# A change to a kernel

A Trainium2 kernel in Tile. Each change is traced through the code before it is run; then its result is given, and at the end why.

## The inputs

From the reference program:

~~~python
D_MODEL = 1024
BATCH = 1
SEQ = 256
DEPTH = 1
ATTN_HEAD_DIM = 128
ATTN_HEADS = D_MODEL // ATTN_HEAD_DIM
D_ATTN = ATTN_HEADS * ATTN_HEAD_DIM
MOBA_BLOCK = 256
MOBA_TOPK = 3
MOBA_QCHUNK = 8
SSM_HEAD_DIM = 64
D_SSM = D_MODEL
SSM_HEADS = D_SSM // SSM_HEAD_DIM
SSM_GROUPS = 2
SSM_STATE = 128
SSM_CONV = 4
SSM_CHUNK = 256
D_XBC = D_SSM + 2 * SSM_GROUPS * SSM_STATE
D_MIX = D_ATTN + D_SSM
D_IN = 3 * D_ATTN + D_SSM + D_XBC + SSM_HEADS
D_FF = ((8 * D_MODEL // 3) + 255) // 256 * 256
FFN_CONV = 3
N_MOD = 6
EPS = 1e-6
DT_MIN = 1e-3
DT_MAX = 1e-1
kernel_name = "hybrid_ssd_moba_convffn_adaln"
_drawn_inputs = setup_inputs
def setup_inputs(seed: int = 0) -> dict:
    key = jax.random.key(seed)
    ks = jax.random.split(key, 24)
    f32 = jnp.float32
    def nrm(k, shape, s):
        return jax.random.normal(k, shape, f32) * s
    def gain(k, shape):
        return 1.0 + 0.02 * jax.random.normal(k, shape, f32)
    dt0 = jnp.exp(jax.random.uniform(ks[10], (DEPTH, SSM_HEADS), f32)
                  * (math.log(DT_MAX) - math.log(DT_MIN)) + math.log(DT_MIN))
    return {
        "x": jax.random.normal(ks[0], (BATCH, SEQ, D_MODEL), f32),
        "c": jax.random.normal(ks[1], (BATCH, D_MODEL), f32),
        "w_ada": nrm(ks[2], (DEPTH, D_MODEL, N_MOD * D_MODEL), 0.5 * D_MODEL ** -0.5),
        "b_ada": nrm(ks[3], (DEPTH, N_MOD * D_MODEL), 0.02),
        "norm1_g": gain(ks[4], (DEPTH, D_MODEL)),
        "w_in": nrm(ks[5], (DEPTH, D_MODEL, D_IN), D_MODEL ** -0.5),
        "q_norm_g": gain(ks[6], (DEPTH, ATTN_HEAD_DIM)),
        "k_norm_g": gain(ks[7], (DEPTH, ATTN_HEAD_DIM)),
        "conv_ssm_w": nrm(ks[8], (DEPTH, SSM_CONV, D_XBC), SSM_CONV ** -0.5),
        "conv_ssm_b": nrm(ks[9], (DEPTH, D_XBC), 0.02),
        "dt_bias": dt0 + jnp.log(-jnp.expm1(-dt0)),
        "a_log": jnp.log(jax.random.uniform(ks[11], (DEPTH, SSM_HEADS), f32, minval=1.0, maxval=16.0)),
        "d_skip": gain(ks[12], (DEPTH, SSM_HEADS)),
        "ssm_norm_g": gain(ks[13], (DEPTH, D_SSM)),
        "attn_norm_g": gain(ks[14], (DEPTH, D_ATTN)),
        "w_out": nrm(ks[15], (DEPTH, D_MIX, D_MODEL), D_MIX ** -0.5),
        "norm2_g": gain(ks[16], (DEPTH, D_MODEL)),
        "w_up": nrm(ks[17], (DEPTH, D_MODEL, 2 * D_FF), D_MODEL ** -0.5),
        "conv_ffn_w": nrm(ks[18], (DEPTH, FFN_CONV, 2 * D_FF), FFN_CONV ** -0.5),
        "conv_ffn_b": nrm(ks[19], (DEPTH, 2 * D_FF), 0.02),
        "w_down": nrm(ks[20], (DEPTH, D_FF, D_MODEL), D_FF ** -0.5),
    }
def setup_inputs(seed=0):
    import zlib
    import numpy as np
    out = dict(_drawn_inputs(seed))
    spreads = {}
    factors = {'norm1_g': 8.0,
     'q_norm_g': 8.0,
     'k_norm_g': 8.0,
     'conv_ssm_b': 22.701,
     'd_skip': 64.0,
     'ssm_norm_g': 24.23,
     'attn_norm_g': 25.277,
     'norm2_g': 8.0,
     'conv_ffn_b': 8.0}
    for name, (base, spread) in spreads.items():
        noise = np.random.default_rng([zlib.crc32(name.encode()), seed]).standard_normal(out[name].shape)
        drawn = base * np.exp(spread * noise) if base else spread * noise
        out[name] = __import__('jax').numpy.asarray(drawn.astype(out[name].dtype))
    for name, factor in factors.items():
        out[name] = (out[name] * factor).astype(out[name].dtype)
    return out
~~~

## The kernel

This version passes the check below.

~~~python
from contextlib import ExitStack
import concourse.bass as bass
import concourse.tile as tile
from concourse import mybir
from concourse.masks import make_identity
from concourse._compat import with_exitstack
F32 = mybir.dt.float32
F32R = mybir.dt.float32r
AF = mybir.ActivationFunctionType
OP = mybir.AluOpType
AX = mybir.AxisListType
S = 256
D = 1024
KT = D // 128
NH = 8
SH = 16
D_FF = 2816
NF = D_FF // 128
EPS = 1e-6
LAG = 2
NEG = -1.0e30
SCALE = 128.0 ** -0.5
N_VEC = 48 + 8 + 12 * 4 + 12 + 8 * 2 + 8 + 8 + 44 * 3 + 44 + 1 + 2
V_BADA = 0
V_N1 = 48
V_N2 = 56
V_CW = 64
V_CB = 112
V_DSK = 124
V_SNG = 132
V_ANG = 140
V_FW = 148
V_FB = 280
V_QG = 324
V_KG = 325
V_DTB = 326
V_ALL = 327
@with_exitstack
def mixer_ffn(ctx: ExitStack, tc: tile.TileContext, xT_d, c_d, vec_d, alog_d, ada_d,
              win1_d, winz_d, winq_d, wout_d, wup_d, wdn_d, out_d):
    nc = tc.nc
    sb = ctx.enter_context(tc.tile_pool(name="sb", bufs=1))
    ps = ctx.enter_context(tc.tile_pool(name="ps", bufs=1, space=bass.MemoryType.PSUM))
    dr = ctx.enter_context(tc.tile_pool(name="dr", bufs=1, space=bass.MemoryType.DRAM))
    act, dve, pool, pe, sp = nc.scalar, nc.vector, nc.gpsimd, nc.tensor, nc.sync
    def T(shape, name, dt=F32, tag=None):
        return sb.tile(shape, dt, name=name, tag=tag or name)
    class Ring:
        def __init__(self, n, shape, name, dt=F32, tiles=None, tag=None):
            self.t = tiles or [T(shape, f"{name}{i}", dt, tag=f"{tag or name}{i}") for i in range(n)]
            self.i = -1
        def __call__(self):
            self.i += 1
            return self.t[self.i % len(self.t)]
    bank = [ps.tile([128, 512], F32, name=f"bank{i}") for i in range(8)]
    RAW, HL, ADA, LA = 5, 6, 3, 3
    raw_r = Ring(RAW, [128, 1024], "raw")
    hi_r = Ring(HL, [128, 1024], "whi", F32R)
    lo_r = Ring(HL, [128, 1024], "wlo", F32R)
    ada_r = Ring(ADA, [128, 1024], "ada")
    chunks = []
    for kt in range(KT):
        chunks.append((win1_d[kt, :, 0:1024], 1024))
        chunks.append((win1_d[kt, :, 1024:1936], 912))
    chunks += [(winz_d[i], 1024) for i in range(5)]
    chunks += [(winq_d[i], 1024) for i in range(24)]
    chunks += [(wout_d[i], 1024) for i in range(16)]
    for i in range(NF + LAG):
        if i < NF:
            chunks.append((wup_d[i], 1024))
            chunks.append((wup_d[NF + i], 1024))
        if i >= LAG:
            chunks.append((wdn_d[i - LAG], 1024))
    NCHUNK = len(chunks)
    items = []
    for kt in range(KT):
        items += [("a", 2 * kt), ("a", 2 * kt + 1), ("w", 2 * kt), ("w", 2 * kt + 1)]
    na = 16
    for i in range(16, NCHUNK):
        items.append(("w", i))
        if 23 <= i and na < 40 or i >= 72 and i % 3 == 0 and na < 48:
            items.append(("a", na))
            na += 1
    st = {"item": 0, "split": 0, "get": 0, "afree": 0}
    raws, adas, ready = {}, {}, {}
    def advance():
        while st["item"] < len(items):
            kind, i = items[st["item"]]
            if kind == "w":
                if i >= st["split"] + RAW:
                    return
                ap, n = chunks[i]
                t = raw_r()
                sp.dma_start(t[:, :n], ap)
                raws[i] = (t, n)
            else:
                if i >= st["afree"] + ADA:
                    return
                t = ada_r()
                sp.dma_start(t, ada_d[i])
                adas[i] = t
            st["item"] += 1
    def split():
        i = st["split"]
        t, w = raws.pop(i)
        hi, lo = hi_r(), lo_r()
        act.activation(hi[:, :w], t[:, :w], AF.Copy)
        dve.tensor_tensor(lo[:, :w], t[:, :w], hi[:, :w].bitcast(F32), op=OP.subtract)
        ready[i] = (hi, lo)
        st["split"] += 1
        advance()
    def prep(la=LA):
        while st["split"] < min(st["get"] + 1 + la, NCHUNK):
            split()
    def get(la=LA):
        prep(la)
        i = st["get"]
        st["get"] += 1
        return ready.pop(i)
    cb = T([128, 1024], "cb")
    vec = T([128, V_ALL], "vec")
    alog = T([128, SH], "alog")
    xT = T([128, KT, S], "xT")
    sp.dma_start(cb, bass.AP(tensor=c_d.tensor, offset=c_d.offset, ap=[[0, 128], [1, D]]))
    act.dma_start(vec, vec_d)
    act.dma_start(alog, bass.AP(tensor=alog_d.tensor, offset=alog_d.offset, ap=[[0, 128], [1, SH]]))
    sp.dma_start(xT[:, 0:4], xT_d[:, 0:4])
    sp.dma_start(xT[:, 4:8], xT_d[:, 4:8])
    advance()
    epsc = T([128, 1], "epsc")
    pool.memset(epsc, EPS)
    ident = T([128, 128], "ident")
    make_identity(nc, ident)
    ones = T([128, 128], "ones")
    pool.memset(ones, 1.0)
    tri = T([128, 384], "tri")
    pool.memset(tri, 1.0)
    for o in (0, 256):
        pool.affine_select(out=tri[:, o:o + 128], in_=tri[:, o:o + 128], compare_op=OP.is_ge, fill=0.0,
                           base=0, pattern=[[1, 128]], channel_multiplier=-1)
    mask = T([128, 128], "mask")
    pool.memset(mask, 0.0)
    pool.affine_select(out=mask, in_=mask, compare_op=OP.is_ge, fill=NEG, base=0,
                       pattern=[[-1, 128]], channel_multiplier=1)
    mod = T([128, 48], "mod")
    junk = T([128, 1024], "junk", mybir.dt.bfloat16)
    sc = cb
    act.activation(sc, cb, AF.Silu)
    warm = T([128, 1], "warm")
    act.activation(warm, epsc, AF.Sqrt)
    def ada_dve(i):
        t = adas.pop(i)
        dve.scalar_tensor_tensor(junk, t, 1.0, sc, op0=OP.mult, op1=OP.mult, accum_out=mod[:, i:i + 1])
        st["afree"] = i + 1
        advance()
    def ada_mul(i):
        pool.tensor_tensor(adas[i], adas[i], sc, op=OP.mult)
    def ada_sum(i):
        t = adas.pop(i)
        act.activation(t, t, AF.Copy, accum_out=mod[:, i:i + 1])
        st["afree"] = i + 1
        advance()
    def ada_bias(a, b):
        dve.tensor_tensor(mod[:, a:b], mod[:, a:b], vec[:, V_BADA + a:V_BADA + b], op=OP.add)
    hbuf = Ring(3, [128, S], "hbuf")
    hhi = T([128, KT, S], "hhi", F32R)
    hlo = T([128, KT, S], "hlo", F32R)
    sq_r = Ring(3, [128, S], "sq")
    rt = Ring(2, [128, 4], "rt")
    rb = T([128, S], "rb")
    acc = T([128, S], "accs")
    def rms_sum(parts, n, pb):
        for t in range(2):
            for i, p in enumerate(parts):
                pe.matmul(pb[:, t:t + 1], p[:, t * 128:(t + 1) * 128], ones[:, 0:1],
                          start=(i == 0), stop=(i == len(parts) - 1))
        r = rt()
        act.activation(r[:, 0:2], pb[:, 0:2], AF.Sqrt, bias=epsc, scale=1.0 / n)
        dve.reciprocal(r[:, 2:4], r[:, 0:2])
        return r
    def rms_rows(r, pb, out_sb):
        for t in range(2):
            pe.transpose(pb[:, 256 + t * 128:384 + t * 128], r[:, 2 + t:3 + t].to_broadcast([128, 128]), ident)
        dve.tensor_copy(out_sb, pb[:, 256:512])
    def square_add(i, src, dst, last):
        s = sq_r()
        act.activation(s, src, AF.Square)
        if i == 0:
            pool.tensor_scalar(dst, s, 1.0, None, op0=OP.mult)
        elif i < last:
            pool.tensor_tensor(dst, dst, s, op=OP.add)
        return s
    sq8 = T([128, KT, S], "sq8", tag="big_x")
    for kt in range(KT):
        if kt % 2:
            act.activation(sq8[:, kt], xT[:, kt], AF.Square)
        else:
            dve.tensor_tensor(sq8[:, kt], xT[:, kt], xT[:, kt], op=OP.mult)
    rms_rows(rms_sum([sq8[:, kt] for kt in range(KT)], D, bank[7]), bank[7], rb)
    def h_tile(kt, g, shift, eng):
        xr = hbuf()
        eng.tensor_tensor(xr, xT[:, kt], rb, op=OP.mult)
        h = hbuf()
        dve.tensor_scalar(h, xr, g, shift, op0=OP.mult, op1=OP.add)
        act.activation(hhi[:, kt], h, AF.Copy)
        dve.tensor_tensor(hlo[:, kt], h, hhi[:, kt].bitcast(F32), op=OP.subtract)
    def mm3(out, w, h, start, stop):
        pe.matmul(out, w[0], h[0], start=start, stop=False, skip_group_check=True)
        pe.matmul(out, w[1], h[0], start=False, stop=False, skip_group_check=True)
        pe.matmul(out, w[0], h[1], start=False, stop=stop, skip_group_check=True)
    def sl(w, c):
        return w[0][:, c], w[1][:, c]
    def blk(k):
        return slice(k * 128, k * 128 + 128)
    gcol = T([128, 16], "gcol")
    def half(b, i):
        return bank[b][:, i * 256:i * 256 + 256]
    def s1_acc(i):
        return half(i // 2, i % 2)
    off = {i: (0, i * 128) for i in range(8)}
    off.update({i: (1, (i - 8) * 128) for i in range(8, 12)})
    off.update({13: (1, 512), 14: (1, 640), 15: (1, 768), 12: (1, 896)})
    first = list(range(12)) + [13, 12, 14, 15]
    final = list(range(8)) + [14, 15, 13, 12, 8, 9, 10, 11]
    for kt in range(KT):
        if kt == 0:
            ada_dve(0)
        else:
            ada_sum(2 * kt)
        ada_dve(2 * kt + 1)
        ada_bias(2 * kt, 2 * kt + 2)
        dve.scalar_tensor_tensor(gcol[:, kt:kt + 1], mod[:, 2 * kt:2 * kt + 1], 1.0,
                                 vec[:, V_N1 + kt:V_N1 + kt + 1], op0=OP.add, op1=OP.mult)
        h_tile(kt, gcol[:, kt:kt + 1], mod[:, 2 * kt + 1:2 * kt + 2], pool if kt else dve)
        if kt < KT - 1:
            ada_mul(2 * kt + 2)
        ws = [get(0), get(0)]
        for i in (first if kt == 0 else final):
            c, o = off[i]
            m = 16 if i == 12 else 128
            mm3(s1_acc(i)[:m], sl(ws[c], slice(o, o + m)), (hhi[:, kt], hlo[:, kt]),
                start=(kt == 0 and i in (0, 2, 4, 6, 8, 10, 13, 14)), stop=(kt == KT - 1))
    zs = T([128, 8, S], "zs", tag="big_z")
    xsT = T([128, 8, S], "xsT", tag="big_x")
    xdt = T([128, 2, 1024], "xdt", tag="big_xdt")
    bcT = T([128, 4, S], "bcT")
    cv_r = Ring(4, [128, S], "cv")
    dts = T([16, S], "dts")
    dtc = T([128, 2, SH], "dtc")
    tmp = [T([128, 2, SH], f"tmp{i}") for i in range(5)]
    da = T([128, 2, SH], "da")
    acum = T([128, 2, SH], "acum")
    nacum = T([128, 2, SH], "nacum")
    acT = T([16, S], "acT")
    acd = dr.tile([16, S], F32, name="acd")
    cbm = T([128, 2, 384], "cbm")
    m_r = Ring(4, [128, 384], "m")
    rssm = T([128, 2, S], "rssm")
    accg = [T([128, S], "accg0"), T([128, S], "accg1")]
    qk_r = Ring(3, [128, 512], "qk")
    qT = T([128, NH, S], "qT", tag="big_qT")
    kT = T([128, NH, S], "kT", tag="big_kT")
    vS = T([128, 2, 1024], "vS", tag="big_v")
    ssq = T([128, 4, 8], "ssq")
    rqk = T([128, 4, 8], "rqk")
    gqk = T([128, 1], "gqk")
    pT_r = Ring(3, [128, 384], "pT")
    sm_r = Ring(3, [128, 8], "sm")
    X = {}
    def silu_z(i, src):
        act.activation(zs[:, i], src, AF.Silu)
    def after_s1():
        silu_z(1, s1_acc(14))
        silu_z(2, s1_acc(15))
        silu_z(0, s1_acc(13))
        act.activation(dts, s1_acc(12)[:16], AF.Identity, bias=vec[:16, V_DTB:V_DTB + 1])
    def conv(i):
        src = s1_acc(i)
        a = cv_r()
        w = V_CW + 4 * i
        act.activation(a, src, AF.Identity, bias=vec[:, V_CB + i:V_CB + i + 1], scale=vec[:, w + 3:w + 4])
        for s in (1, 2, 3):
            dve.scalar_tensor_tensor(a[:, s:], src[:, :S - s], vec[:, w + 3 - s:w + 4 - s], a[:, s:],
                                     op0=OP.mult, op1=OP.add)
        act.activation(xsT[:, i] if i < 8 else bcT[:, i - 8], a, AF.Silu)
    def dt_a():
        pb = bank[4]
        for t in range(2):
            pe.transpose(pb[:, t * 16:t * 16 + 16], dts[:, blk(t)], ident[:16, :16])
        x, u, y, z, w = tmp
        dve.tensor_copy(x, pb[:, 0:32].rearrange("p (t h) -> p t h", t=2))
        dve.tensor_scalar(u, x, -1.0, None, op0=OP.mult)
        dve.tensor_tensor(u, u, x, op=OP.min)
        act.activation(y, u, AF.Exp)
        act.activation(alog, alog, AF.Exp)
    def dt_b():
        x, u, y, z, w = tmp
        dve.tensor_scalar(z, y, 2.0, None, op0=OP.add)
        dve.reciprocal(z, z)
        dve.tensor_tensor(z, z, y, op=OP.mult)
        dve.tensor_tensor(w, z, z, op=OP.mult)
        dve.tensor_scalar(y, w, 1.0 / 15, 1.0 / 13, op0=OP.mult, op1=OP.add)
        for n in (11, 9, 7, 5, 3, 1):
            dve.tensor_tensor(y, y, w, op=OP.mult)
            dve.tensor_scalar(y, y, 1.0 / n, None, op0=OP.add)
        dve.tensor_tensor(y, y, z, op=OP.mult)
        dve.tensor_scalar(x, x, 0.0, None, op0=OP.max)
        dve.scalar_tensor_tensor(dtc, y, 2.0, x, op0=OP.mult, op1=OP.add)
        dve.scalar_tensor_tensor(da, dtc, -1.0, alog[:, None, :].to_broadcast([128, 2, SH]),
                                 op0=OP.mult, op1=OP.mult)
    def dt_c():
        pb = bank[4]
        pe.matmul(pb[:, 64:80], tri[:, 0:128], da[:, 0], start=True, stop=True)
        pe.matmul(pb[:, 80:96], tri[:, 128:256], da[:, 0], start=True, stop=False)
        pe.matmul(pb[:, 80:96], tri[:, 256:384], da[:, 1], start=False, stop=True)
        dve.tensor_copy(acum, pb[:, 64:96].rearrange("p (t h) -> p t h", t=2))
        dve.tensor_scalar(nacum, acum, -1.0, None, op0=OP.mult)
    def dt_d():
        pb = bank[4]
        for t in range(2):
            pe.transpose(pb[:16, 128 + t * 128:256 + t * 128], acum[:, t], ident)
        act.activation(acT, pb[:16, 128:384], AF.Copy)
        act.dma_start(acd, acT)
    def c_dot_b(g):
        pb = bank[0]
        pe.matmul(pb[:, 0:256], bcT[:, g, 0:128], bcT[:, 2 + g], start=True, stop=True)
        pe.matmul(pb[:, 256:384], bcT[:, g, 128:256], bcT[:, 2 + g, 128:256], start=True, stop=True)
        dve.tensor_tensor(cbm[:, g], pb[:, 0:384], tri, op=OP.mult)
    def x_by_token(t, hf):
        pb = bank[t]
        for i in range(4):
            pe.transpose(pb[:, blk(i)], xsT[:, hf * 4 + i, blk(t)], ident)
        dve.tensor_tensor(xdt[:, t, hf * 512:(hf + 1) * 512].rearrange("p (h c) -> p h c", c=64),
                          pb.rearrange("p (h c) -> p h c", c=64),
                          dtc[:, t, hf * 8:hf * 8 + 8].unsqueeze(2).to_broadcast([128, 8, 64]), op=OP.mult)
    def ab_load(h):
        if h == 0:
            X["ab"] = Ring(4, [128, S], "ab", tag="cv")
        if h < SH:
            X["ab", h] = X["ab"]()
            sp.dma_start(X["ab", h], acd[h:h + 1, :].to_broadcast([128, S]))
    def decay(h):
        ab = X.pop(("ab", h))
        m = m_r()
        dve.tensor_scalar(m[:, 0:256], ab, nacum[:, 0, h:h + 1], 0.0, op0=OP.add, op1=OP.min)
        dve.tensor_scalar(m[:, 256:384], ab[:, 128:256], nacum[:, 1, h:h + 1], 0.0, op0=OP.add, op1=OP.min)
        act.activation(m, m, AF.Exp)
        pool.tensor_tensor(m, m, cbm[:, h // 8], op=OP.mult)
        ab_load(h + 4)
        X["m", h] = m
    def ssd_y(i):
        pb = bank[2 + i % 2]
        for j in range(2):
            h = 2 * i + j
            m = X.pop(("m", h))
            o = pb[64 * j:64 * j + 64]
            hs = slice(h * 64, h * 64 + 64)
            pe.matmul(o[:, 0:256], xdt[:, 0, hs], m[:, 0:256], start=True, stop=False, skip_group_check=True)
            pe.matmul(o[:, 128:256], xdt[:, 1, hs], m[:, 256:384], start=False, stop=True, skip_group_check=True)
        dve.scalar_tensor_tensor(xsT[:, i], xsT[:, i], vec[:, V_DSK + i:V_DSK + i + 1], pb[:, 0:256],
                                 op0=OP.mult, op1=OP.add)
        dve.tensor_tensor(xsT[:, i], xsT[:, i], zs[:, i], op=OP.mult)
        square_add(i % 4, xsT[:, i], accg[i // 4], 4)
    def ssm_sum(g):
        X["rs", g] = rms_sum([accg[g]], 512, bank[g])
    def ssm_rows(g):
        rms_rows(X.pop(("rs", g)), bank[g], rssm[:, g])
    def ssm_alloc():
        X["yhi"] = T([128, 8, S], "yhi", F32R, tag="big_z")
        X["ylo"] = T([128, 8, S], "ylo", F32R, tag="big_xdt")
    def scaled(src, g, r, hi, lo):
        y = hbuf()
        dve.scalar_tensor_tensor(y, src, g, r, op0=OP.mult, op1=OP.mult)
        act.activation(hi, y, AF.Copy)
        dve.tensor_tensor(lo, y, hi.bitcast(F32), op=OP.subtract)
    def ssm_out(i):
        scaled(xsT[:, i], vec[:, V_SNG + i:V_SNG + i + 1], rssm[:, i // 4], X["yhi"][:, i], X["ylo"][:, i])
    def v_evac(hf, bs):
        for t in range(2):
            act.activation(vS[:, t, hf * 512:(hf + 1) * 512], bs[t], AF.Copy)
    def qk_evac(m, hf, t, b):
        c = 2 * m + t
        x = qk_r()
        act.activation(x, b, AF.Copy)
        for i in range(4):
            j = sq_r()
            act.activation(j[:, 0:128], x[:, blk(i)], AF.Square, accum_out=ssq[:, c, hf * 4 + i:hf * 4 + i + 1])
        X["qk", m, hf, t] = x
    def qk_scale(m, hf, t):
        c = 2 * m + t
        hs = slice(hf * 4, hf * 4 + 4)
        rr = rqk[:, c, hs]
        act.activation(rr, ssq[:, c, hs], AF.Sqrt, bias=epsc, scale=1.0 / 128)
        dve.reciprocal(rr, rr)
        if m == 0:
            dve.tensor_scalar(rr, rr, SCALE, None, op0=OP.mult)
        else:
            x = X["qk", m, hf, t]
            x3 = x.rearrange("p (h d) -> p h d", d=128)
            dve.tensor_tensor(x3, x3, rr.unsqueeze(2).to_broadcast([128, 4, 128]), op=OP.mult)
    def qk_trans(m, hf, t):
        x = X.pop(("qk", m, hf, t))
        pb = bank[t]
        for i in range(4):
            pe.transpose(pb[:, blk(i)], x[:, blk(i)], ident)
        dst = (qT, kT)[m][:, hf * 4:hf * 4 + 4, blk(t)]
        src = pb.rearrange("p (h c) -> p h c", c=128)
        if m == 0:
            act.activation(dst, src, AF.Copy)
        else:
            act.activation(dst, src, AF.Copy, scale=gqk)
    def attn_alloc():
        X["p"] = Ring(4, [128, 384], "p", tag="m")
        X["yat"] = T([128, 8, S], "yat", tag="big_x")
    def scores(h):
        pb = bank[h % 2]
        pe.matmul(pb[:, 0:128], qT[:, h, 0:128], kT[:, h, 0:128], start=True, stop=True)
        pe.matmul(pb[:, 128:384], qT[:, h, 128:256], kT[:, h], start=True, stop=True)
        p = X["p"]()
        s = sm_r()
        r0, r1 = rqk[:, 0, h:h + 1], rqk[:, 1, h:h + 1]
        dve.scalar_tensor_tensor(p[:, 0:128], pb[:, 0:128], r0, mask, op0=OP.mult, op1=OP.add)
        dve.tensor_scalar(p[:, 128:256], pb[:, 128:256], r1, None, op0=OP.mult)
        dve.scalar_tensor_tensor(p[:, 256:384], pb[:, 256:384], r1, mask, op0=OP.mult, op1=OP.add)
        dve.tensor_reduce(s[:, 0:1], p[:, 0:128], axis=AX.X, op=OP.max, negate=True)
        act.activation(p[:, 0:128], p[:, 0:128], AF.Exp, bias=s[:, 0:1], accum_out=s[:, 2:3])
        dve.tensor_reduce(s[:, 1:2], p[:, 128:384], axis=AX.X, op=OP.max, negate=True)
        act.activation(p[:, 128:384], p[:, 128:384], AF.Exp, bias=s[:, 1:2], accum_out=s[:, 3:4])
        X["p", h] = p, s
    def softmax(h):
        p, s = X["p", h]
        dve.reciprocal(s[:, 4:6], s[:, 2:4])
        dve.tensor_scalar(p[:, 0:128], p[:, 0:128], s[:, 4:5], None, op0=OP.mult)
        dve.tensor_scalar(p[:, 128:384], p[:, 128:384], s[:, 5:6], None, op0=OP.mult)
    def ptrans(h):
        p, _ = X.pop(("p", h))
        pb = bank[2]
        for i in range(3):
            pe.transpose(pb[:, blk(i)], p[:, blk(i)], ident)
        pt = pT_r()
        act.activation(pt, pb[:, 0:384], AF.Copy)
        X["pt", h] = pt
    def pv(h):
        pt = X.pop(("pt", h))
        pb = bank[3]
        pe.matmul(pb[:, 0:256], vS[:, 0, blk(h)], pt[:, 0:256], start=True, stop=False, skip_group_check=True)
        pe.matmul(pb[:, 128:256], vS[:, 1, blk(h)], pt[:, 256:384], start=False, stop=True, skip_group_check=True)
        yat = X["yat"]
        act.activation(yat[:, h], pb[:, 0:256], AF.Copy)
        square_add(h, yat[:, h], acc, 8)
    def attn_sum():
        X["ra"] = rms_sum([acc], D, bank[0])
    def attn_rows():
        rms_rows(X.pop("ra"), bank[0], rb)
        X["ahi"] = T([128, 8, S], "ahi", F32R, tag="big_qT")
        X["alo"] = T([128, 8, S], "alo", F32R, tag="big_kT")
    def attn_out(i):
        scaled(X["yat"][:, i], vec[:, V_ANG + i:V_ANG + i + 1], rb, X["ahi"][:, i], X["alo"][:, i])
    at = {}
    def put(u, f, *a):
        at.setdefault(u, []).append((f, a))
    put(0, after_s1)
    put(0, conv, 8)
    put(0, conv, 9)
    put(1, conv, 10)
    put(1, conv, 11)
    put(1, dt_a)
    put(2, dt_b)
    put(3, dt_c)
    put(4, dt_d)
    for i in range(8):
        put(2 + i, conv, i)
    put(4, c_dot_b, 0)
    put(5, c_dot_b, 1)
    put(6, x_by_token, 0, 0)
    put(7, x_by_token, 1, 0)
    put(10, x_by_token, 0, 1)
    put(11, x_by_token, 1, 1)
    Y0 = 12
    for h in range(4):
        put(10, ab_load, h)
    for i in range(8):
        put(Y0 - 1 + i, decay, 2 * i)
        put(Y0 - 1 + i, decay, 2 * i + 1)
        put(Y0 + i, ssd_y, i)
    put(Y0 + 5, ssm_sum, 0)
    put(Y0 + 6, ssm_rows, 0)
    put(Y0 + 9, ssm_sum, 1)
    put(Y0 + 10, ssm_rows, 1)
    put(Y0 + 9, ssm_alloc)
    for i in range(8):
        put(Y0 + 10 + i // 2 if i >= 4 else Y0 + 9 + i // 2, ssm_out, i)
    for j in range(4):
        m, hf = divmod(j, 2)
        u = 5 + 4 * (j + 1)
        for t in range(2):
            put(u, qk_scale, m, hf, t)
            put(u + 1, qk_trans, m, hf, t)
    put(4, lambda: dve.tensor_tensor(gqk, vec[:, V_QG:V_QG + 1], vec[:, V_KG:V_KG + 1], op=OP.mult))
    A0 = 23
    put(A0, attn_alloc)
    for h in range(8):
        put(A0 + h, scores, h)
        put(A0 + h + 1, softmax, h)
        put(A0 + h + 2, ptrans, h)
        put(A0 + h + 4, pv, h)
    put(A0 + 12, attn_sum)
    put(A0 + 13, attn_rows)
    for i in range(8):
        put(A0 + 13, attn_out, i)
    for i in range(16, 40):
        u = i - 14
        put(u, ada_mul, i)
        put(u + 1, ada_sum, i)
    put(28, ada_bias, 16, 40)
    def side(u):
        for f, a in at.pop(u, []):
            f(*a)
    zo = [half(b, 0) for b in (7, 6, 5, 7, 6)]
    for i in range(5):
        w = get()
        side(i)
        for kt in range(KT):
            mm3(zo[i], sl(w, blk(kt)), (hhi[:, kt], hlo[:, kt]), start=(kt == 0), stop=(kt == KT - 1))
        silu_z(3 + i, zo[i])
    for j in range(6):
        m, hf = divmod(j, 2)
        bs = (bank[4], bank[6]) if j % 2 else (bank[5], bank[7])
        for q4 in range(4):
            w = get()
            side(5 + 4 * j + q4)
            for k2 in range(2):
                kt = q4 * 2 + k2
                wc = slice(k2 * 512, k2 * 512 + 512)
                for t in range(2):
                    pe.matmul(bs[t], hhi[:, kt, blk(t)], w[0][:, wc], start=(kt == 0), stop=False)
                    pe.matmul(bs[t], hhi[:, kt, blk(t)], w[1][:, wc], start=False, stop=False)
                    pe.matmul(bs[t], hlo[:, kt, blk(t)], w[0][:, wc], start=False, stop=(kt == KT - 1))
        if m == 2:
            v_evac(hf, bs)
        else:
            for t in range(2):
                qk_evac(m, hf, t, bs[t])
    def oacc(d):
        return half((5, 7, 4, 6)[d // 2], d % 2)
    for d in range(8):
        w = get()
        side(29 + d)
        for kt in range(8):
            mm3(oacc(d), sl(w, blk(kt)), (X["yhi"][:, kt], X["ylo"][:, kt]), start=(kt == 0 and d % 2 == 0), stop=False)
    assert not at, at
    for d in range(8):
        w = get()
        for kt in range(8):
            mm3(oacc(d), sl(w, blk(kt)), (X["ahi"][:, kt], X["alo"][:, kt]), start=False, stop=(kt == 7))
        if d % 2:
            for e in (d - 1, d):
                dve.scalar_tensor_tensor(xT[:, e], oacc(e), mod[:, 16 + e:17 + e], xT[:, e], op0=OP.mult, op1=OP.add)
                s = square_add(e, xT[:, e], acc, 7)
    dve.scalar_tensor_tensor(gcol[:, 8:16], mod[:, 24:40:2], 1.0, vec[:, V_N2:V_N2 + 8], op0=OP.add, op1=OP.mult)
    prep()
    rms_rows(rms_sum([acc, s], D, bank[0]), bank[0], rb)
    for kt in range(KT):
        h_tile(kt, gcol[:, 8 + kt:9 + kt], mod[:, 25 + 2 * kt:26 + 2 * kt], pool if kt % 2 else dve)
    fbuf = T([128, 8, S], "fbuf", tag="big_v")
    fsp = T([128, 8, S], "fsp", F32R, tag="big_z")
    obuf = T([128, 8, S], "obuf", tag="big_x")
    cg_r = Ring(4, None, None, tiles=[fbuf[:, j] for j in range(4)])
    cv2_r = Ring(4, None, None, tiles=[fbuf[:, 4 + j] for j in range(4)])
    fhi_r = Ring(4, None, None, tiles=[fsp[:, j] for j in range(4)])
    flo_r = Ring(4, None, None, tiles=[fsp[:, 4 + j] for j in range(4)])
    def fconv(a, i, src):
        w = V_FW + 3 * i
        act.activation(a, src, AF.Identity, bias=vec[:, V_FB + i:V_FB + i + 1], scale=vec[:, w + 2:w + 3])
        for s in (1, 2):
            dve.scalar_tensor_tensor(a[:, s:], src[:, :S - s], vec[:, w + 2 - s:w + 3 - s], a[:, s:],
                                     op0=OP.mult, op1=OP.add)
    def down(f, first, last):
        w = get()
        for d in range(8):
            mm3(oacc(d), sl(w, blk(d)), f, start=(first and d % 2 == 0), stop=last)
    def up(i):
        w = get()
        pg, pv_ = half(2 * i % 4, 0), half((2 * i + 1) % 4, 0)
        for kt in range(KT):
            mm3(pg, sl(w, blk(kt)), (hhi[:, kt], hlo[:, kt]), start=(kt == 0), stop=(kt == KT - 1))
        g, v = cg_r(), cv2_r()
        fconv(g, i, pg)
        act.activation(g, g, AF.Silu)
        w = get()
        for kt in range(KT):
            mm3(pv_, sl(w, blk(kt)), (hhi[:, kt], hlo[:, kt]), start=(kt == 0), stop=(kt == KT - 1))
        fconv(v, NF + i, pv_)
        dve.tensor_tensor(v, v, g, op=OP.mult)
        fh, fl = fhi_r(), flo_r()
        act.activation(fh, v, AF.Copy)
        dve.tensor_tensor(fl, v, fh.bitcast(F32), op=OP.subtract)
        return fh, fl
    fs = {}
    for i in range(NF + LAG):
        if i < NF:
            fs[i] = up(i)
        if i >= LAG:
            down(fs.pop(i - LAG), i == LAG, i == NF + LAG - 1)
        if 4 <= i < 12:
            ada_mul(36 + i)
        if 5 <= i < 13:
            ada_sum(35 + i)
        if i == 13:
            ada_bias(40, 48)
    for d in range(0, 8, 2):
        for e in (d, d + 1):
            dve.scalar_tensor_tensor(obuf[:, e], oacc(e), mod[:, 40 + e:41 + e], xT[:, e], op0=OP.mult, op1=OP.add)
        sp.dma_start(out_d[:, d:d + 2], obuf[:, d:d + 2])
def kernel(**inputs):
    import numpy as np
    import concourse.bacc as _bacc
    import concourse.tile as _tile
    from concourse import mybir as _mybir
    from concourse.bass_utils import run_bass_kernel_spmd as _run
    a = {k: np.asarray(v) for k, v in inputs.items()}
    def cols(v):
        return v.reshape(-1, 128).T
    x = a["x"][0]
    w_in = a["w_in"][0]
    arr = {}
    arr["xT"] = x.T.reshape(KT, 128, S).transpose(1, 0, 2)
    arr["c"] = a["c"][0]
    sec = lambda s: [s * 8 + i for i in range(8)]
    pair = lambda u, v: [t for i in range(8) for t in (u * 8 + i, v * 8 + i)]
    mod_order = pair(1, 0) + sec(2) + pair(4, 3) + sec(5)
    wada = a["w_ada"][0].T.reshape(48, 128, D)[mod_order]
    arr["ada"] = wada
    bada = a["b_ada"][0].reshape(48, 128)[mod_order].T
    dtb = np.zeros((128, 1), np.float32)
    dtb[:SH, 0] = a["dt_bias"][0]
    dsk = np.repeat(a["d_skip"][0], 64)
    vec = [bada, cols(a["norm1_g"][0]), cols(a["norm2_g"][0]),
           a["conv_ssm_w"][0].reshape(4, 12, 128).transpose(2, 1, 0).reshape(128, 48),
           cols(a["conv_ssm_b"][0]), cols(dsk), cols(a["ssm_norm_g"][0]), cols(a["attn_norm_g"][0]),
           a["conv_ffn_w"][0].reshape(3, 44, 128).transpose(2, 1, 0).reshape(128, 132),
           cols(a["conv_ffn_b"][0]), a["q_norm_g"][0][:, None], a["k_norm_g"][0][:, None], dtb]
    arr["vec"] = np.concatenate(vec, axis=1)
    arr["alog"] = a["a_log"][0]
    q, k, v, z, xbc, dt = np.split(w_in, [1024, 2048, 3072, 4096, 5632], axis=1)
    arr["win1"] = np.concatenate([xbc, z[:, :384], dt], axis=1).reshape(KT, 128, 1936)
    def tiles(w):
        n = w.shape[1] // 128
        kt = w.shape[0] // 128
        return w.reshape(kt, 128, n, 128).transpose(2, 1, 0, 3).reshape(n, 128, kt * 128)
    arr["winz"] = tiles(z[:, 384:])
    arr["winq"] = np.concatenate([q, k, v], axis=1).reshape(4, 2, 128, 6, 512).transpose(3, 0, 2, 1, 4).reshape(24, 128, 1024)
    w_out = a["w_out"][0]
    arr["wout"] = np.concatenate([tiles(w_out[1024:]), tiles(w_out[:1024])], axis=0)
    arr["wup"] = tiles(a["w_up"][0])
    arr["wdn"] = a["w_down"][0].reshape(NF, 128, D)
    nc = _bacc.Bacc("TRN2", target_bir_lowering=False, num_devices=1)
    arrays, args = {}, []
    for name in ["xT", "c", "vec", "alog", "ada", "win1", "winz", "winq", "wout", "wup", "wdn"]:
        t = np.ascontiguousarray(arr[name])
        arrays[f"in_{name}_dram"] = t
        args.append(nc.dram_tensor(f"in_{name}_dram", t.shape, _mybir.dt.from_np(t.dtype), kind="ExternalInput").ap())
    args.append(nc.dram_tensor("out_0_dram", (128, KT, S), _mybir.dt.from_np(np.dtype("float32")),
                               kind="ExternalOutput").ap())
    with _tile.TileContext(nc) as tc:
        mixer_ffn(tc, *args)
    r = _run(nc, [arrays], core_ids=[0])
    o = np.asarray(r.results[0]["out_0_dram"])
    return o.transpose(2, 1, 0).reshape(1, S, D)
~~~

## The check

Each version is built for the chip and then run in the instruction-level simulator with its race detector on. The run must end, and the outputs must be finite and agree with the reference within bounds. A version can fail by a data race, a semaphore race, a deadlock, NaN or inf, wrong values, a read of memory that it has not written, or a refusal by the build. The simulator fills memory that was never written with NaN and refuses most reads of bytes that still belong to an earlier tile. Tile gives a tile its slot at its first write; tiles of one tag take their slots in the order in which the code first writes them, while other ready work may be reordered; a deadlock over slots is found when the kernel is built.

## Change 1, to the kernel above

~~~diff
--- before.py
+++ after.py
@@ -6,6 +6,7 @@
 from concourse._compat import with_exitstack
 F32 = mybir.dt.float32
 F32R = mybir.dt.float32r
+I32 = mybir.dt.int32
 AF = mybir.ActivationFunctionType
 OP = mybir.AluOpType
 AX = mybir.AxisListType
@@ -58,6 +59,8 @@
     hi_r = Ring(HL, [128, 1024], "whi", F32R)
     lo_r = Ring(HL, [128, 1024], "wlo", F32R)
     ada_r = Ring(ADA, [128, 1024], "ada")
+    ada_x = [T([128, 2, 1024], f"adax{j}", tag=t) for j, t in enumerate(("big_qT", "big_kT", "big_v"))]
+    ada_s1 = Ring(0, None, None, tiles=ada_r.t + [t[:, j] for t in ada_x for j in range(2)])
     chunks = []
     for kt in range(KT):
         chunks.append((win1_d[kt, :, 0:1024], 1024))
@@ -94,9 +97,9 @@
                 sp.dma_start(t[:, :n], ap)
                 raws[i] = (t, n)
             else:
-                if i >= st["afree"] + ADA:
+                if i >= st["afree"] + (9 if i < 16 else ADA):
                     return
-                t = ada_r()
+                t = ada_s1() if i < 16 else ada_r()
                 sp.dma_start(t, ada_d[i])
                 adas[i] = t
             st["item"] += 1
@@ -118,10 +121,11 @@
         st["get"] += 1
         return ready.pop(i)
     cb = T([128, 1024], "cb")
+    crow = T([1, D], "crow", tag="big_xdt")
     vec = T([128, V_ALL], "vec")
     alog = T([128, SH], "alog")
     xT = T([128, KT, S], "xT")
-    sp.dma_start(cb, bass.AP(tensor=c_d.tensor, offset=c_d.offset, ap=[[0, 128], [1, D]]))
+    sp.dma_start(crow, c_d)
     act.dma_start(vec, vec_d)
     act.dma_start(alog, bass.AP(tensor=alog_d.tensor, offset=alog_d.offset, ap=[[0, 128], [1, SH]]))
     sp.dma_start(xT[:, 0:4], xT_d[:, 0:4])
@@ -143,9 +147,15 @@
     pool.affine_select(out=mask, in_=mask, compare_op=OP.is_ge, fill=NEG, base=0,
                        pattern=[[-1, 128]], channel_multiplier=1)
     mod = T([128, 48], "mod")
+    for j in range(8):
+        pe.matmul(bank[2][:, 0:128], ident, ones, start=True, stop=True)
+    act.activation(alog, alog, AF.Exp)
+    sc = cb
+    for j in range(2):
+        b = bank[j]
+        pe.matmul(b, ones[0:1, :], crow[:, j * 512:(j + 1) * 512], start=True, stop=True)
+        act.activation(sc[:, j * 512:(j + 1) * 512], b, AF.Silu)
     junk = T([128, 1024], "junk", mybir.dt.bfloat16)
-    sc = cb
-    act.activation(sc, cb, AF.Silu)
     warm = T([128, 1], "warm")
     act.activation(warm, epsc, AF.Sqrt)
     def ada_dve(i):
@@ -175,12 +185,23 @@
                 pe.matmul(pb[:, t:t + 1], p[:, t * 128:(t + 1) * 128], ones[:, 0:1],
                           start=(i == 0), stop=(i == len(parts) - 1))
         r = rt()
-        act.activation(r[:, 0:2], pb[:, 0:2], AF.Sqrt, bias=epsc, scale=1.0 / n)
-        dve.reciprocal(r[:, 2:4], r[:, 0:2])
+        act.activation(r[:, 2:4], pb[:, 0:2], AF.Sqrt, bias=epsc, scale=1.0 / n)
+        dve.reciprocal(r[:, 0:2], r[:, 2:4])
         return r
+    nw = [T([128, 32], "nw0"), T([128, 32], "nw1")]
+    nwi = T([128, 32], "nwi", I32)
+    def rsqrt(out, x, n, w):
+        m, t, i = nw[0][:, :w], nw[1][:, :w], nwi[:, :w]
+        dve.tensor_scalar(m, x, 1.0 / n, EPS, op0=OP.mult, op1=OP.add)
+        dve.tensor_scalar(i, m.bitcast(I32), 1, None, op0=OP.arith_shift_right)
+        dve.tensor_scalar(out.bitcast(I32), i, -1.0, 1597463007.0, op0=OP.mult, op1=OP.add)
+        for _ in range(3):
+            dve.tensor_tensor(t, out, out, op=OP.mult)
+            dve.scalar_tensor_tensor(t, t, -0.5, m, op0=OP.mult, op1=OP.mult)
+            dve.scalar_tensor_tensor(out, t, 1.5, out, op0=OP.add, op1=OP.mult)
     def rms_rows(r, pb, out_sb):
         for t in range(2):
-            pe.transpose(pb[:, 256 + t * 128:384 + t * 128], r[:, 2 + t:3 + t].to_broadcast([128, 128]), ident)
+            pe.transpose(pb[:, 256 + t * 128:384 + t * 128], r[:, t:t + 1].to_broadcast([128, 128]), ident)
         dve.tensor_copy(out_sb, pb[:, 256:512])
     def square_add(i, src, dst, last):
         s = sq_r()
@@ -221,7 +242,7 @@
     off.update({i: (1, (i - 8) * 128) for i in range(8, 12)})
     off.update({13: (1, 512), 14: (1, 640), 15: (1, 768), 12: (1, 896)})
     first = list(range(12)) + [13, 12, 14, 15]
-    final = list(range(8)) + [14, 15, 13, 12, 8, 9, 10, 11]
+    final = list(range(8)) + [12, 14, 15, 13, 8, 9, 10, 11]
     for kt in range(KT):
         if kt == 0:
             ada_dve(0)
@@ -261,8 +282,8 @@
     qT = T([128, NH, S], "qT", tag="big_qT")
     kT = T([128, NH, S], "kT", tag="big_kT")
     vS = T([128, 2, 1024], "vS", tag="big_v")
-    ssq = T([128, 4, 8], "ssq")
-    rqk = T([128, 4, 8], "rqk")
+    ssq = T([128, 2, 2, 2, 4], "ssq")
+    rqk = T([128, 2, 2, 2, 4], "rqk")
     gqk = T([128, 1], "gqk")
     pT_r = Ring(3, [128, 384], "pT")
     sm_r = Ring(3, [128, 8], "sm")
@@ -270,10 +291,10 @@
     def silu_z(i, src):
         act.activation(zs[:, i], src, AF.Silu)
     def after_s1():
+        act.activation(dts, s1_acc(12)[:16], AF.Identity, bias=vec[:16, V_DTB:V_DTB + 1])
         silu_z(1, s1_acc(14))
         silu_z(2, s1_acc(15))
         silu_z(0, s1_acc(13))
-        act.activation(dts, s1_acc(12)[:16], AF.Identity, bias=vec[:16, V_DTB:V_DTB + 1])
     def conv(i):
         src = s1_acc(i)
         a = cv_r()
@@ -292,7 +313,6 @@
         dve.tensor_scalar(u, x, -1.0, None, op0=OP.mult)
         dve.tensor_tensor(u, u, x, op=OP.min)
         act.activation(y, u, AF.Exp)
-        act.activation(alog, alog, AF.Exp)
     def dt_b():
         x, u, y, z, w = tmp
         dve.tensor_scalar(z, y, 2.0, None, op0=OP.add)
@@ -361,10 +381,17 @@
                                  op0=OP.mult, op1=OP.add)
         dve.tensor_tensor(xsT[:, i], xsT[:, i], zs[:, i], op=OP.mult)
         square_add(i % 4, xsT[:, i], accg[i // 4], 4)
-    def ssm_sum(g):
-        X["rs", g] = rms_sum([accg[g]], 512, bank[g])
-    def ssm_rows(g):
-        rms_rows(X.pop(("rs", g)), bank[g], rssm[:, g])
+    def tok_sum(o, x):
+        for t in range(2):
+            pe.matmul(o[:, t:t + 1], x[:, blk(t)], ones[:, 0:1], start=True, stop=True)
+    def ssm_sum():
+        for g in range(2):
+            tok_sum(bank[0][:, 2 * g:2 * g + 2], accg[g])
+        X["rs"] = rt()
+        rsqrt(X["rs"], bank[0][:, 0:4], 512, 4)
+    def ssm_rows():
+        for g in range(2):
+            rms_rows(X["rs"][:, 2 * g:2 * g + 2], bank[g], rssm[:, g])
     def ssm_alloc():
         X["yhi"] = T([128, 8, S], "yhi", F32R, tag="big_z")
         X["ylo"] = T([128, 8, S], "ylo", F32R, tag="big_xdt")
@@ -379,25 +406,20 @@
         for t in range(2):
             act.activation(vS[:, t, hf * 512:(hf + 1) * 512], bs[t], AF.Copy)
     def qk_evac(m, hf, t, b):
-        c = 2 * m + t
         x = qk_r()
         act.activation(x, b, AF.Copy)
         for i in range(4):
             j = sq_r()
-            act.activation(j[:, 0:128], x[:, blk(i)], AF.Square, accum_out=ssq[:, c, hf * 4 + i:hf * 4 + i + 1])
+            dve.scalar_tensor_tensor(j[:, 0:128], x[:, blk(i)], 1.0, x[:, blk(i)], op0=OP.mult, op1=OP.mult,
+                                     accum_out=ssq[:, m, hf, t, i:i + 1])
         X["qk", m, hf, t] = x
-    def qk_scale(m, hf, t):
-        c = 2 * m + t
-        hs = slice(hf * 4, hf * 4 + 4)
-        rr = rqk[:, c, hs]
-        act.activation(rr, ssq[:, c, hs], AF.Sqrt, bias=epsc, scale=1.0 / 128)
-        dve.reciprocal(rr, rr)
-        if m == 0:
-            dve.tensor_scalar(rr, rr, SCALE, None, op0=OP.mult)
-        else:
-            x = X["qk", m, hf, t]
-            x3 = x.rearrange("p (h d) -> p h d", d=128)
-            dve.tensor_tensor(x3, x3, rr.unsqueeze(2).to_broadcast([128, 4, 128]), op=OP.mult)
+    def qk_rsqrt(a, b):
+        f = ssq.rearrange("p m h t i -> p (m h t i)")
+        r = rqk.rearrange("p m h t i -> p (m h t i)")
+        rsqrt(r[:, a:b], f[:, a:b], 128, b - a)
+    def k_scale(hf, t):
+        x3 = X["qk", 1, hf, t].rearrange("p (h d) -> p h d", d=128)
+        dve.tensor_tensor(x3, x3, rqk[:, 1, hf, t].unsqueeze(2).to_broadcast([128, 4, 128]), op=OP.mult)
     def qk_trans(m, hf, t):
         x = X.pop(("qk", m, hf, t))
         pb = bank[t]
@@ -418,7 +440,7 @@
         pe.matmul(pb[:, 128:384], qT[:, h, 128:256], kT[:, h], start=True, stop=True)
         p = X["p"]()
         s = sm_r()
-        r0, r1 = rqk[:, 0, h:h + 1], rqk[:, 1, h:h + 1]
+        r0, r1 = (rqk[:, 0, h // 4, t, h % 4:h % 4 + 1] for t in range(2))
         dve.scalar_tensor_tensor(p[:, 0:128], pb[:, 0:128], r0, mask, op0=OP.mult, op1=OP.add)
         dve.tensor_scalar(p[:, 128:256], pb[:, 128:256], r1, None, op0=OP.mult)
         dve.scalar_tensor_tensor(p[:, 256:384], pb[:, 256:384], r1, mask, op0=OP.mult, op1=OP.add)
@@ -449,7 +471,9 @@
         act.activation(yat[:, h], pb[:, 0:256], AF.Copy)
         square_add(h, yat[:, h], acc, 8)
     def attn_sum():
-        X["ra"] = rms_sum([acc], D, bank[0])
+        tok_sum(bank[0], acc)
+        X["ra"] = rt()
+        rsqrt(X["ra"][:, 0:2], bank[0][:, 0:2], D, 2)
     def attn_rows():
         rms_rows(X.pop("ra"), bank[0], rb)
         X["ahi"] = T([128, 8, S], "ahi", F32R, tag="big_qT")
@@ -483,31 +507,33 @@
         put(Y0 - 1 + i, decay, 2 * i)
         put(Y0 - 1 + i, decay, 2 * i + 1)
         put(Y0 + i, ssd_y, i)
-    put(Y0 + 5, ssm_sum, 0)
-    put(Y0 + 6, ssm_rows, 0)
-    put(Y0 + 9, ssm_sum, 1)
-    put(Y0 + 10, ssm_rows, 1)
-    put(Y0 + 9, ssm_alloc)
+    put(Y0 + 9, ssm_sum)
+    put(Y0 + 10, ssm_rows)
+    put(Y0 + 10, ssm_alloc)
     for i in range(8):
-        put(Y0 + 10 + i // 2 if i >= 4 else Y0 + 9 + i // 2, ssm_out, i)
-    for j in range(4):
-        m, hf = divmod(j, 2)
-        u = 5 + 4 * (j + 1)
-        for t in range(2):
-            put(u, qk_scale, m, hf, t)
-            put(u + 1, qk_trans, m, hf, t)
-    put(4, lambda: dve.tensor_tensor(gqk, vec[:, V_QG:V_QG + 1], vec[:, V_KG:V_KG + 1], op=OP.mult))
-    A0 = 23
+        put(Y0 + 10 + i // 2, ssm_out, i)
+    for t in range(2):
+        put(10, qk_trans, 0, 0, t)
+        put(14, qk_trans, 0, 1, t)
+        put(17, k_scale, 0, t)
+        put(18, qk_trans, 1, 0, t)
+        put(21, k_scale, 1, t)
+        put(22, qk_trans, 1, 1, t)
+    at[17].insert(len(at[17]) - 2, (qk_rsqrt, (0, 24)))
+    at[21].insert(len(at[21]) - 2, (qk_rsqrt, (24, 32)))
+    put(4, lambda: dve.scalar_tensor_tensor(gqk, vec[:, V_QG:V_QG + 1], SCALE, vec[:, V_KG:V_KG + 1],
+                                            op0=OP.mult, op1=OP.mult))
+    A0 = 20
     put(A0, attn_alloc)
     for h in range(8):
         put(A0 + h, scores, h)
         put(A0 + h + 1, softmax, h)
         put(A0 + h + 2, ptrans, h)
-        put(A0 + h + 4, pv, h)
-    put(A0 + 12, attn_sum)
-    put(A0 + 13, attn_rows)
+        put(25 + h, pv, h)
+    put(33, attn_sum)
+    put(34, attn_rows)
     for i in range(8):
-        put(A0 + 13, attn_out, i)
+        put(34 + i // 4, attn_out, i)
     for i in range(16, 40):
         u = i - 14
         put(u, ada_mul, i)
@@ -549,6 +575,7 @@
         for kt in range(8):
             mm3(oacc(d), sl(w, blk(kt)), (X["yhi"][:, kt], X["ylo"][:, kt]), start=(kt == 0 and d % 2 == 0), stop=False)
     assert not at, at
+    tail = []
     for d in range(8):
         w = get()
         for kt in range(8):
@@ -556,10 +583,11 @@
         if d % 2:
             for e in (d - 1, d):
                 dve.scalar_tensor_tensor(xT[:, e], oacc(e), mod[:, 16 + e:17 + e], xT[:, e], op0=OP.mult, op1=OP.add)
-                s = square_add(e, xT[:, e], acc, 7)
+                s = square_add(e, xT[:, e], acc, 6)
+                tail.append(s)
     dve.scalar_tensor_tensor(gcol[:, 8:16], mod[:, 24:40:2], 1.0, vec[:, V_N2:V_N2 + 8], op0=OP.add, op1=OP.mult)
     prep()
-    rms_rows(rms_sum([acc, s], D, bank[0]), bank[0], rb)
+    rms_rows(rms_sum([acc] + tail[6:], D, bank[0]), bank[0], rb)
     for kt in range(KT):
         h_tile(kt, gcol[:, 8 + kt:9 + kt], mod[:, 25 + 2 * kt:26 + 2 * kt], pool if kt % 2 else dve)
     fbuf = T([128, 8, S], "fbuf", tag="big_v")
@@ -625,7 +653,7 @@
     w_in = a["w_in"][0]
     arr = {}
     arr["xT"] = x.T.reshape(KT, 128, S).transpose(1, 0, 2)
-    arr["c"] = a["c"][0]
+    arr["c"] = a["c"]
     sec = lambda s: [s * 8 + i for i in range(8)]
     pair = lambda u, v: [t for i in range(8) for t in (u * 8 + i, v * 8 + i)]
     mod_order = pair(1, 0) + sec(2) + pair(4, 3) + sec(5)
~~~

### Trace

1. The hunks in order.
- `I32` is added.
- `ada_x` is three [128,2,1024] tiles on tags big_qT, big_kT, big_v. `ada_s1` is a ring of 3 + 6 = 9 buffers.
- `advance` uses a limit of 9 and `ada_s1` for i < 16.
- `crow` [1,1024] on tag big_xdt replaces the broadcast load of `cb`.
- Eight matmuls go into bank 2, the `alog` Exp is moved up, and `sc` is made by K=1 matmuls into banks 0 and 1 with Silu.
- `rms_sum` and `rms_rows` swap columns. `rsqrt` is new, with `nw0`, `nw1`, `nwi`.
- `final` is reordered; `ssq` and `rqk` become 5-D; `dts` comes first in `after_s1`; the Exp leaves `dt_a`.
- `ssm_sum`, `ssm_rows`, `tok_sum`, `qk_evac`, `qk_rsqrt`, `k_scale`, the `scores` indices and `attn_sum` change.
- The schedule changes: A0 = 20, pv at 25+h, ssm at 21 and 22.
- The tail squares leave 6 and 7 out of `acc`. The host passes `c` as (1,1024).

2. Ring of nine. Chunk i < 16 takes slot i % 9: 0..2 are the ada tiles, 3,4 adax0, 5,6 adax1, 7,8 adax2, then 9..11 the ada tiles, 12,13 adax0, 14,15 adax1. Load i needs i < afree + 9, so chunk i-9 has been consumed in program order. Chunk 16 takes `ada_r.t[0]`, last held by chunk 9; it needs afree >= 14, so 9 is done. Chunks 17 and 18 reuse the slots of 10 and 11 under tighter limits. No live data is overwritten.

3. Is `adas[2kt+2]` present at `ada_mul`? The first `advance` runs a0,a1,w0,w1,a2,a3,w2,w3,a4,a5,w4 and stops at w5. `ada_mul(2)` finds a2. Each kt splits two weights and opens two more w and a pairs, so the lead holds through kt=6, where a14 is needed.

4. Tags. adax0 and adax1 are last read at chunks 13 and 15, within stage 1. `qT` is first written at step 10, `kT` at 18, `vS` after step 24. `crow` is last read by the two K=1 matmuls before stage 1, and `xdt` is first written at step 6. Every slot wait points at earlier code, so no cycle forms.

5. `sc`. `crow` is [1,1024] from `c_d` (1,1024). `pe.matmul(b, ones[0:1, :], crow[:, j*512...])` gives [128,512] fp32, 2048 bytes, exactly one bank. K is 1, both operands start at partition 0, and `ones` is memset beforehand. Silu writes both halves of `cb` before `ada_dve(0)` reads it. Banks 0 and 1 are next written with start=True by accumulators 0 and 2, after those reads under Tile's bank tracking. Bank 2's warm-up results are unread, and accumulator 4 restarts that bank.

6. `alog`: one Exp, after its DMA; the one in `dt_a` is gone. It is applied once, before `dt_b`.

7. `final` changes order only for kt >= 1, where no start is set. Accumulators 12 and 13 share bank 6; the only start there is on 13 at kt=0, ahead of 12. No bits are cleared late.

8. `rms_sum` puts the root in 2:4 and the reciprocal in 0:2; `rms_rows` reads r[:, t:t+1]. Consistent.

9. `rsqrt`. m = x/n + EPS, with a single PSUM input. The shift is on an int32 view into int32. The Trainium skill's page on DVE scalar operands says shifts act on raw bits with a raw immediate. Is the magic step safe in fp32? i near 5e8 and 1597463007 round to steps of at most 128, giving about 1e-5 relative error in the guess. Three Newton steps take 3.4% to 0.17%, to about 4e-6, then below fp32 rounding. t = -0.5·m·y², y = (t+1.5)·y is the right recurrence. Width is at most 24 of 32.
`X["rs"].bitcast(I32)` is called on a whole tile, where the passing code calls bitcast on slices. Whole tiles do take `.rearrange` elsewhere; the method is unseen, so only a small residual risk remains.

10. ssq/rqk. The flat index is m·16 + hf·8 + t·4 + i. At 17, columns 0:24 are needed; j=2 (m=1, hf=0) is evacuated after side(16). At 21, columns 24:32; j=3 is evacuated after side(20). The last two entries of at[17] and at[21] at insertion are the k_scales, so `insert(len - 2)` places rsqrt in front of them. Later puts only append. `scores` reads rqk[:,0,h//4,t,h%4], matching the layout. SCALE moves into `gqk`, applied once to k: the product is unchanged.

11. qk ring of 3. j=0 takes slots 0,1 and is transposed at 10; j=1 slots 2,0, at 14; j=2 slots 1,2, at 18; j=3 slots 0,1, at 22. Each is drained before reuse. The scores of heads 4..7 start at 24, after kT's second half at 22.

12. Attention pipeline. The pT ring has 3: ptrans(3) at 25 overwrites the slot pv(0) reads at 25. Which comes first? pv(0) was put in loop turn h=0, ptrans(3) in turn 3, so pv(0) is first. The same holds for pv(4) and ptrans(7) at 29. p slots of 4: scores(4) at 24 follows ptrans(0) at 22. `p` shares tags with `m`, whose last read is ssd_y(7) at 19, before scores(0) at 20. v: heads 0..3 are evacuated after side(24) and read at 25..28; heads 4..7 after side(28), read from 29. Exact, but in order.

13. big_x. `yat` is first written by pv(0) at 25; `xsT` is last read by ssm_out(7) at 22 + 3 = 25. The ssm_out puts precede the attention puts, so the read is earlier in code and the slot hand-over is satisfiable. `yhi` (big_z) and `ylo` (big_xdt) are allocated at 22, after ssd_y at 19, and filled by 25, before use at 29.

14. ssm statistics at 21. `tok_sum` fills bank 0 columns 0..3, each with start and stop. Both accg are complete at 19, since square_add has last=4. `rt` is [128,4], fully written, and the next `rt()` takes the other slot. Rows at 22 use bank g columns 256..511 and are evacuated in code order before scores(2). attn_sum at 33 follows pv(7) at 32; rows at 34, attn_out at 34 and 35, under the last step 36. `assert not at` holds.

15. Tail. e=0 copies, 1..5 add, and 6 and 7 stay in `sq` slots. tail[6:] is those two, consecutive in a ring of 3 with no later call before `rms_sum`. All eight squares are counted.

16. Space. raw/hi/lo/ada 81920; cb to mask to warm 18980 (100900); hbuf, hhi, hlo, sq, rt, rb, acc 24608 (125508); big_x/z/xdt 24576 and gcol 64 (150148); bcT to acT 11392 (161540); cbm, m, rssm, accg, qk 19456 (180996); qT/kT/v 24576, ssq/rqk 256, gqk 4, pT 4608, sm 100-odd (about 210540). The new nw tiles add 384: about 210924, with some 120 of padding. The limit is about 208 KiB, so it fits.

17. Weighing. No fault was met. The riskiest access is yat's first write over xsT, closed by `put(Y0 + 10 + i // 2, ssm_out, i)` standing before `put(25 + h, pv, h)`; next is the pT reuse at 25+h, closed by the same loop order. What remains is builder acceptance of the integer-view operations. The forecast is a pass.

Verdict before the run: it passes the check (chance of passing: 88 in 100).

### Result

The version passed the check.

## Why change 1 passed

A near version read memory that it had not written, or went out of bounds:

~~~text
RuntimeError: Attempt to read data for sbuf tensor vS_742 (id: 91) accessed memory that's potentially conflicting with
  - adax2_93 (line 48, id: 28)
~~~

From that version to this one:

~~~diff
--- before.py
+++ after.py
@@ -530,9 +530,9 @@
         put(A0 + h + 1, softmax, h)
         put(A0 + h + 2, ptrans, h)
-        put(A0 + h + 4, pv, h)
-    put(A0 + 12, attn_sum)
-    put(A0 + 13, attn_rows)
+        put(25 + h, pv, h)
+    put(33, attn_sum)
+    put(34, attn_rows)
     for i in range(8):
-        put(A0 + 13, attn_out, i)
+        put(34 + i // 4, attn_out, i)
     for i in range(16, 40):
         u = i - 14
~~~

`pv(h)` multiplies with `vS[:, 0, blk(h)]`, so that half of `vS` must be copied in earlier in program order. `v_evac(hf, bs)` does this after the four `side(5 + 4 * j + q4)` calls of its group. For j=4 (heads 0 to 3) these are sides 21 to 24; for j=5 (heads 4 to 7), 25 to 28. The first legal side is thus 25 for head 0 and 29 for head 4. `put(25 + h, pv, h)` gives exactly those, with no slack.

The near version's `put(A0 + h + 4, pv, h)`, with A0 = 20, places pv(0) at side 24, before any write of `vS`. A tile gets its slot at its first write, so tag big_v still belonged to adax2, which the message names with `vS`. pv(4) at 28 would likewise precede its half (not run). The rule is the checker's stated one, and the timing comes from the code.

The same line also moves a second access. pv(0) makes the first write of `yat` on big_x, and `ssm_out` 6 and 7 read `xsT` on that tag at side 25. At 24 that write precedes those reads in the code. At 25 it follows them, as their puts come first. The sums moved too: pv(7) is at 32, and `attn_sum` at 33.

On a chip. No chip run of this version is shown, and a pass in the simulator leaves that open.

The trace in hindsight. The forecast was right. Step 12 decided it: heads 0 to 3 evacuated after side(24) and read at 25 to 28, the rest after side(28) and read from 29. Step 13 closed the `yat` and `xsT` order.

Step 9, "shifts act on raw bits", is wrong about its source: the Trainium skill's page on DVE scalar operands names logical shifts there, while the code uses `arith_shift_right`. For the positive `m` both give the same bits.

Step 16, "sm 100-odd", is false: 3 slots of 8 fp32 values are 96 bytes. The sum becomes 210536, and 210920 with the new tiles.

The result settles step 9's open doubt about `bitcast` on a whole tile, and that the integer-view operations build and simulate. No step rested on left-out lines.

To carry over. When a software-pipelined schedule is moved earlier, recompute for each consumer the side at which its producer outside the schedule table runs, here `v_evac` after sides 24 and 28. Check also the first write of every tile that takes over a tag against the old tile's last read.
